# Hybrid attention transformer block with a top-4 mixture of experts

A Trainium2 kernel in raw Bass, and a series of changes to it. Each change is traced through the code, then its result is given.

The kernel runs one block over 256 tokens of width 1024: a norm, softmax heads with forget gates beside gated linear attention heads, an output projection, a router, 32 experts with four per token, and a final norm. The sync engine streams weights through an eight-slot ring, whose reuse is paced by `unit_used` and whose arrival is counted per slot. The tensor engine multiplies into eight PSUM banks, the scalar engine does activations and copies, and the vector engine does elementwise work and the residual adds. Experts run in groups of four inside a device loop, each on 64 gathered token slots, and further levels run only when an expert has more than 64 tokens. Named semaphores with absolute counts order every hand-over between engines.

## The inputs

The reference program's inputs, by name, type and shape:

~~~text
x: float32 [1, 256, 1024]
norm1_g: float32 [1, 1024]
w_in: float32 [1, 1024, 3096]
fox_f_bias: float32 [1, 8]
gla_gate_up: float32 [1, 16, 256]
gla_gate_bias: float32 [1, 256]
gla_norm_g: float32 [1, 128]
w_out: float32 [1, 1024, 1024]
norm2_g: float32 [1, 1024]
router_w: float32 [1, 1024, 32]
router_b: float32 [1, 32]
exp_w_in: float32 [1, 32, 1024, 2048]
exp_b_in: float32 [1, 32, 2048]
exp_w_out: float32 [1, 32, 1024, 1024]
exp_b_out: float32 [1, 32, 1024]
final_g: float32 [1024]
~~~

## The kernel

This version passes the check below. Parts that the changes do not touch are left out, as marked.

~~~python
import concourse.bass as bass
from concourse import mybir
from contextlib import ExitStack
FP32 = mybir.dt.float32
INT32 = mybir.dt.int32
UINT32 = mybir.dt.uint32
ALU = mybir.AluOpType
ACT = mybir.ActivationFunctionType
AX = mybir.AxisListType
P = 128
D = 1024
S = 256
KD = D // P
TT = S // P
CHUNK = 64
NCH = S // CHUNK
FH, FD = 8, 64
FW = FH * FD
GH, GK, GV = 4, 64, 128
GKW, GVW = GH * GK, GH * GV
RANK, TAU = 16, 16.0
E, TOPK, DFF = 32, 4, 1024
KF = DFF // P
LIMIT, ALPHA, EPS = 7.0, 1.702, 1e-5
NEG = -1e30
C_FQ, C_FK, C_FV = 0, FW, 2 * FW
C_FF = 3 * FW
C_GQ = C_FF + FH
C_GK = C_GQ + GKW
C_GV = C_GK + GKW
C_LOW = C_GV + GVW
C_OUT = C_LOW + RANK
NSM = FH + RANK
SLOTS = 64
LEVELS = S // SLOTS
RING = 8
UW = 4096
MIX_UNITS = 8
EX_UNITS = 6
GROUP = 4
GROUPS = E // GROUP
FILLS = GROUP * EX_UNITS // RING
LEVEL_FILLS = FILLS * GROUPS
def build(nc, x, norm1_g, w_in, fox_f_bias, gla_gate_up, gla_gate_bias, gla_norm_g, w_out,
          norm2_g, router_w, router_b, exp_w_in, exp_b_in, exp_w_out, exp_b_out, final_g, out):
    ctx = ExitStack()
    with ctx:
        def sb(name, shape, dt=FP32):
            return ctx.enter_context(nc.sbuf_tensor(name, shape, dt))
        def sem(name):
            return ctx.enter_context(nc.semaphore(name))
# ... lines 52 to 82 left out
        ARENA = 13568
        arena = sb("arena", [P, ARENA])
        def area(start, n, parts=P):
            return arena[0:parts, start:start + n]
# ... lines 87 to 100 left out
        ZN, ZR = TT * GKW, 32
# ... lines 102 to 107 left out
        gsig = area(0, 1024).rearrange("p (b n) -> p b n", b=TT)
        osq = area(1024, 1024).rearrange("p (q g n) -> p q g n", q=2, g=4)
        fsum = sb("fsum", [P, TT, FH])
        glowT = area(12032, S, RANK + 1)
        aug_r = sb("aug_r", [P, S])[:]
        decay = sb("decay", [P, 2, NCH])
        smax = sb("smax", [P, FH, TT])
        rsum = sb("rsum", [P, FH, TT])
        rinv = sb("rinv", [P, FH, TT])
        xT = area(2048, 512).rearrange("p (k s) -> p k s", k=KD)
        pick = area(2560, 128).rearrange("p (b s) -> p b s", b=TT)
        gated = area(2688, 256).rearrange("p (b s) -> p b s", b=TT)
        gatedT = area(2944, 256).rearrange("p (b t) -> p b t", b=TT)
        this_e = area(3200, SLOTS, E)
        hg, hl, sig, act_h, y = (area(3456 + 512 * n, 512) for n in range(5))
        actT = area(6016, 512).rearrange("p (c s) -> p c s", c=4)
        hit4 = area(7808, TOPK * E)
        gfin = area(9216, 1024)
        bout = area(10240, 1024, E)
        bin_rows = area(11264, 2048, E)
        junk = [area(3456 + 1024 * b, 1024) for b in range(TT)]
        def mix_block(k):
            return (k + 4) % 8
        ps = ctx.enter_context(nc.psum_tensor("ps", [P, 8, 512], FP32))
        slot_loaded = [sem(f"slot_loaded{s}") for s in range(RING)]
        x_in = [sem(f"x_in{b}") for b in range(TT)]
        names = """unit_used vecs_in half_loaded small_in gate_in bin_in route_in broute_in bout_in gfin_in out_done
            const_ready const_step dve_step act_step
            xrms_ready normed_ready xT_ps vecT_ps vec_ready nT_ready
            small_ps
            fq_sb fk_sb fv_sb gq_sb gk_sb gv_sb gout_sb
            glowT_sb gate_ps zabs_ready zlog_ready flog_ready flogT_ps flogT_sb log_ready
            cum_ps aug_ready suffix_ps suffix_ready total_ps decay_ready
            score_ps score_masked exp_ready prob_ready probT_ps probT_sb fox_ps fox_sb
            kdec_ready upd_ps state_ready o_ps osq_ready osum_ready orms_ready sg_ready gla_ready glaT_ps glaT_sb
            proj_ps resid_ready hrms_ready hT_ps hT_ready logit_ps
            nmax_ready lexp_ready chosen_ready combine_ready
            rank_ps count_ready combT_ps cleared gate0_ps
            picked gather_ps xT_ready this_ready gates_ps hg_ready sig_ready act_ready
            actT_ps actT_sb y_sb gated_ready gatedT_ps gatedT_sb scat_ps scat_added
            squares_ready final_step final_ready""".split()
        s = {n: sem(n) for n in names}
        block = ctx.enter_context(nc.Block())
        w_in_v = w_in[0].rearrange("(k p) n -> p k n", p=P)
        w_out_v = w_out[0].rearrange("(k p) n -> p k n", p=P)
        x_v = x[0].rearrange("(b p) d -> b p d", p=P)
        out_v = out[0].rearrange("(b p) d -> b p d", p=P)
        ewi_v = exp_w_in[0].rearrange("e (k p) n -> e p k n", p=P)
        ewo_v = exp_w_out[0].rearrange("e (k p) n -> e p k n", p=P)
        def slot(n, inner):
            return ring[:, n % RING, :].rearrange("p (k n) -> p k n", n=inner)
        @block.sync
        def _(sp):
            sp.dma_start(resid[:, 0, :], x_v[0]).then_inc(x_in[0], 16)
            sp.dma_start(resid[:, 1, :], x_v[1]).then_inc(x_in[1], 16)
            for row, vec in ((0, norm1_g), (8, norm2_g), (16, gla_norm_g)):
                sp.dma_start(vec_rows[row:row + vec.shape[1] // P, :],
                             vec[0].rearrange("(k p) -> k p", p=P)).then_inc(s["vecs_in"], 16)
            small = {1: ((w_small[:, :, 0:FH], w_in_v[:, :, C_FF:C_FF + FH], "small_in"),
                         (w_small[:, :, FH:NSM], w_in_v[:, :, C_LOW:C_LOW + RANK], "small_in")),
                     2: ((fbias[ZR:ZR + FH, :], fox_f_bias.rearrange("a h -> h a"), "gate_in"),
                         (w_gate[0:RANK, :], gla_gate_up[0], "gate_in"),
                         (w_gate[RANK:RANK + 1, :], gla_gate_bias, "gate_in")),
                     4: ((w_route[:], router_w[0].rearrange("(k p) e -> p k e", p=P), "route_in"),
                         (b_route[:], router_b.broadcast_to([P, E]), "broute_in"))}
            sp.dma_start(slot(0, 512)[:, :, 0:256], w_in_v[:, :, C_FQ:C_FQ + 256])\
                .then_inc(s["half_loaded"], 16)
            sp.dma_start(slot(0, 512)[:, :, 256:512], w_in_v[:, :, C_FQ + 256:C_FQ + 512])\
                .then_inc(slot_loaded[0], 16)
            for u, c in enumerate((C_FQ, C_FK, C_FV, C_GQ, C_GV, C_OUT)):
                if u:
                    sp.dma_start(slot(u, 512), w_in_v[:, :, c:c + 512])\
                        .then_inc(slot_loaded[u], 16)
                for dst, src, done in small.get(u, ()):
                    sp.dma_start(dst, src).then_inc(s[done], 16)
            for u in range(2):
                sp.dma_start(slot(6 + u, D), w_out_v[:, 4 * u:4 * u + 4, :])\
                  .then_inc(slot_loaded[6 + u], 16)
            def load_level(level):
                with sp.Fori(0, GROUPS) as i:
                    for c in range(GROUP * EX_UNITS):
                        j, part = divmod(c, EX_UNITS)
                        e = i * GROUP + j
                        used = MIX_UNITS + c + 1 - RING
                        sp.wait_ge(s["unit_used"],
                                   (level * GROUPS + i) * (GROUP * EX_UNITS) + used)
                        if part < 4:
                            src = ewi_v[e, :, 2 * part:2 * part + 2, :]
                            dst = slot(c, 2 * DFF)
                        else:
                            src = ewo_v[e, :, 4 * (part - 4):4 * (part - 4) + 4, :]
                            dst = slot(c, D)
                        sp.dma_start(dst, src).then_inc(slot_loaded[c % RING], 16)
            load_level(0)
            sp.wait_ge(s["count_ready"], 1)
            most = sp.value_load(n_max_i[0:1, 0:1], min_val=0, max_val=S)
            with sp.If(most > SLOTS):
                with sp.Fori(1, LEVELS) as level:
                    with sp.If(most > level * SLOTS):
                        load_level(level)
            for b in range(TT):
                for half, c in enumerate((slice(0, 512), slice(512, D))):
                    sp.wait_ge(s["final_ready"], 2 * b + half + 1)
                    sp.dma_start(out_v[b, :, c], normed[:, b, c]).then_inc(s["out_done"], 16)
            sp.wait_ge(s["out_done"], 16 * 2 * TT)
        @block.gpsimd
        def _(pool):
            def ready(ins):
                ins.then_inc(s["const_ready"], 1)
            steps = 0
            def link(ins):
                nonlocal steps
                steps += 1
                ins.then_inc(s["const_step"], 1)
            link(nc.gpsimd.memset(eps[:], EPS))
            link(nc.gpsimd.memset(ident[:], 0.0))
            link(nc.gpsimd.memset(upto[:], 1.0))
            link(nc.gpsimd.memset(before[:], 1.0))
            link(nc.gpsimd.memset(mask[:], 0.0))
            link(nc.gpsimd.memset(later[:], 1.0 / TAU))
            link(nc.gpsimd.memset(in_chunk[:], 1.0 / TAU))
            link(nc.gpsimd.memset(aug_l, 0.0))
            link(nc.gpsimd.memset(aug_r, 0.0))
            pool.wait_ge(s["const_step"], steps)
            ready(nc.gpsimd.affine_select(ident[:], ident[:], pattern=[[-1, P]],
                                          compare_op=ALU.not_equal, fill=1.0, base=0,
                                          channel_multiplier=1))
            ready(nc.gpsimd.memset(glowT, 1.0))
            ready(nc.gpsimd.affine_select(upto[:, 0:P], upto[:, 0:P], pattern=[[1, P]],
                                          compare_op=ALU.is_ge, fill=0.0, base=0,
                                          channel_multiplier=-1))
            link(nc.gpsimd.affine_select(later[:], later[:], pattern=[[-1, P]],
                                         compare_op=ALU.is_ge, fill=0.0, base=-1,
                                         channel_multiplier=1))
            pool.wait_ge(s["const_step"], steps)
            ready(nc.gpsimd.affine_select(later[:, 0:CHUNK], later[:, 0:CHUNK],
                                          pattern=[[0, CHUNK]], compare_op=ALU.is_ge, fill=0.0,
                                          base=CHUNK - 1, channel_multiplier=-1))
            ready(nc.gpsimd.affine_select(in_chunk[:, 0:1], in_chunk[:, 0:1], pattern=[[0, 1]],
                                          compare_op=ALU.is_ge, fill=0.0, base=CHUNK - 1,
                                          channel_multiplier=-1))
            ready(nc.gpsimd.affine_select(in_chunk[:, 1:2], in_chunk[:, 1:2], pattern=[[0, 1]],
                                          compare_op=ALU.is_ge, fill=0.0, base=-CHUNK,
                                          channel_multiplier=1))
            ready(nc.gpsimd.affine_select(mask[:, P:S], mask[:, P:S], pattern=[[-1, P]],
                                          compare_op=ALU.is_ge, fill=NEG, base=0,
                                          channel_multiplier=1))
            for n, base in enumerate((0, 32, 65, 97)):
                if n:
                    pool.wait_ge(s["const_step"], steps)
                link(nc.gpsimd.affine_select(aug_l, aug_l, pattern=[[-2, FH // 2], [0, S]],
                                             compare_op=ALU.not_equal, fill=1.0, base=-base,
                                             channel_multiplier=1))
            for base, fill in ((31, 1.0), (63, 0.0), (95, 1.0)):
                pool.wait_ge(s["const_step"], steps)
                link(nc.gpsimd.affine_select(aug_r, aug_r, pattern=[[0, S]],
                                             compare_op=ALU.is_ge, fill=fill, base=base,
                                             channel_multiplier=-1))
            pool.wait_ge(s["const_step"], steps)
            ready(nc.gpsimd.affine_select(before[:], before[:], pattern=[[1, P]],
                                          compare_op=ALU.is_ge, fill=0.0, base=-1,
                                          channel_multiplier=-1))
            ready(nc.gpsimd.iota(slot_int[:], pattern=[[0, 2], [1, SLOTS]], base=1,
                                 channel_multiplier=0))
        CONSTS = 9
        @block.tensor
        def _(pe):
            def mm(o, l, r, start, stop, **kw):
                return nc.tensor.matmul(o, l, r, start=start, stop=stop, **kw)
            def arrived(u):
                pe.wait_ge(slot_loaded[u % RING], 16 * (u // RING + 1))
            def col_major(w, outs):
                for m, o in enumerate(outs):
                    for k in range(KD):
                        last = mm(o, w[:, k, m * P:(m + 1) * P], nT[:, k, :], k == 0, k == KD - 1)
                return last
            def tok_major(w, width, outs):
# ... lines 285 to 288 left out
                return last
            def used(ins):
                ins.then_inc(s["unit_used"], 1)
            pe.wait_ge(s["const_ready"], 1)
            pe.wait_ge(s["vecs_in"], 48)
            nc.tensor.transpose(ps[:, 4, 0:17], vec_rows, ident[0:17, 0:17])\
              .then_inc(s["vecT_ps"], 1)
            for b in range(TT):
                pe.wait_ge(s["normed_ready"], b + 1)
                for k in range(KD):
                    last = nc.tensor.transpose(ps[:, 2 * b + k // 4, (k % 4) * P:(k % 4 + 1) * P],
                                               normed[:, b, k * P:(k + 1) * P], ident[:])
                    if k % 4 == 3:
                        last.then_inc(s["xT_ps"], 1)
            pe.wait_ge(s["nT_ready"], 4)
            pe.wait_ge(s["half_loaded"], 16)
            col_major(slot(0, 512), [ps[:, 0, m * S:(m + 1) * S] for m in range(2)])
            arrived(0)
            used(col_major(slot(0, 512)[:, :, 256:512],
                           [ps[:, 1, m * S:(m + 1) * S] for m in range(2)]))
            arrived(1)
            used(col_major(slot(1, 512), [ps[:, 2 + m // 2, (m % 2) * S:(m % 2 + 1) * S]
                                          for m in range(4)]))
            pe.wait_ge(s["small_in"], 32)
            for k in range(KD):
                mm(ps[0:RANK, 4, 0:S], w_small[:, k, FH:NSM], nT[:, k, :], k == 0, k == KD - 1)
                last = mm(ps[ZR:ZR + FH, 4, 0:S], w_small[:, k, 0:FH], nT[:, k, :],
                          k == 0, k == KD - 1)
            last.then_inc(s["small_ps"], 1)
            arrived(2)
# ... lines 319 to 335 left out
            def running_sums():
                pe.wait_ge(s["flog_ready"], 1)
                for b in range(TT):
                    last = mm(ps[:, 7, b * FH:(b + 1) * FH], fgate[:, b * P:(b + 1) * P],
                              ident[ZR:ZR + FH, ZR:ZR + FH], True, True)
                last.then_inc(s["flogT_ps"], 1)
                pe.wait_ge(s["log_ready"], 1)
                for b in range(TT):
                    last = mm(ps[:, 5, b * GKW:(b + 1) * GKW], later[:],
                              zlog[:, b * GKW:(b + 1) * GKW], True, True)
                last.then_inc(s["suffix_ps"], 1)
                for m in range(2):
                    for b in range(TT):
                        last = mm(ps[:, 6, m * NCH + 2 * b:m * NCH + 2 * b + 2],
                                  zlog[:, b * GKW + m * P:b * GKW + (m + 1) * P],
                                  in_chunk[:], True, True)
                last.then_inc(s["total_ps"], 1)
                pe.wait_ge(s["flogT_sb"], 1)
                for b in range(TT):
                    for row in (0, 32, 64, 96):
                        last = mm(ps[row:row + FH, 4, b * P:S], fsum[:, b, :], upto[:, 0:S - b * P],
                                  b == 0, b == TT - 1)
                last.then_inc(s["cum_ps"], 1)
            pe.wait_ge(s["const_ready"], CONSTS)
            running_sums()
            def scores(pair):
                if pair:
                    pe.wait_ge(s["score_masked"], 2 * pair)
                for b, c, n in ((0, 0, P), (1, P, S)):
                    for lhs, rhs in ((qT[:, pair], kT[:, pair]), (aug_l[:, pair], aug_r)):
                        for par in range(2):
                            lo = par * FD
                            last = mm(ps[:, par, c:c + n], lhs[lo:lo + FD, b * P:(b + 1) * P],
                                      rhs[lo:lo + FD, 0:n], rhs is not aug_r, rhs is aug_r)
                            if rhs is aug_r and b == TT - 1:
                                last.then_inc(s["score_ps"], 1)
            def transpose_probs(pair):
                for h in (2 * pair, 2 * pair + 1):
                    pe.wait_ge(s["prob_ready"], h + 1)
                    if pair:
                        pe.wait_ge(s["probT_sb"], h - 1)
                    for part in range(3):
                        last = nc.tensor.transpose(ps[:, 4 + h % 2, part * P:(part + 1) * P],
                                                   att[:, 1, h % 2, part * P:(part + 1) * P], ident[:])
                    last.then_inc(s["probT_ps"], 1)
            def weigh_values(pair):
                if pair:
                    pe.wait_ge(s["fox_sb"], pair)
                pe.wait_ge(s["probT_sb"], 2 * pair + 2)
                for b in range(TT):
                    for par in range(2):
                        h, lo = 2 * pair + par, par * FD
                        o = ps[lo:lo + FD, 6, (pair % 2) * S + b * P:(pair % 2 + 1) * S]
                        last = mm(o, fv[:, b, h * FD:(h + 1) * FD],
                                  att[:, 2, par, b * S:b * P + S], b == 0, b == TT - 1)
                        if b == TT - 1:
                            last.then_inc(s["fox_ps"], 1)
            def output_gate(b, ks):
                for k in ks:
                    last = mm(ps[:, 7, :], nT[:, k, b * P:(b + 1) * P], slot(5, 512)[:, k, :],
                              k == 0, k == KD - 1)
                return last
            quarters = [(2 * b + odd, 2 * m + par) for b in range(TT) for m in range(GH // 2)
                        for odd in range(2) for par in range(2)]
            def state_updates():
                pe.wait_ge(s["kdec_ready"], 1)
# ... lines 402 to 448 left out
            pe.wait_ge(s["fox_sb"], 3)
            pe.wait_ge(s["score_masked"], FH)
            for half in range(2):
                out_proj(0, half, range(0, 3))
            weigh_values(3)
            pe.wait_ge(s["probT_sb"], FH)
            for half in range(2):
                out_proj(1, half, range(0, 3))
# ... lines 457 to 475 left out
            def route(b, half):
                pe.wait_ge(s["hT_ready"], 2 * b + half + 1)
                for k in range(4 * half, 4 * half + 4):
                    last = mm(ps[:, 4 * b, 0:E], nT[:, k, b * P:(b + 1) * P], w_route[:, k, :],
                              k == 0, k == KD - 1)
                if half:
                    last.then_inc(s["logit_ps"], 1)
# ... lines 483 to 491 left out
            route(0, 0)
            transpose_h(1, 0)
            route(0, 1)
            used(out_proj(1, 1, range(4, 8)))
            route(1, 0)
            transpose_h(1, 1)
            route(1, 1)
            def gather(n):
                pe.wait_ge(s["picked"], n + 1)
                for k in range(KD):
                    for b in range(TT):
                        last = mm(ps[:, 3, k * SLOTS:(k + 1) * SLOTS],
                                  normed[:, b, k * P:(k + 1) * P], pick[:, b, :],
                                  b == 0, b == TT - 1)
                last.then_inc(s["gather_ps"], 1)
            def add_biases(n):
                pe.wait_ge(s["this_ready"], n + 1)
                for bank in range(2):
                    for half in range(2):
                        mm(ps[half * SLOTS:(half + 1) * SLOTS, bank, :], this_e,
                           bin_rows[:, (2 * bank + half) * 512:(2 * bank + half + 1) * 512],
                           True, False)
            pe.wait_ge(s["bin_in"], 16)
            add_biases(0)
            pe.wait_ge(s["chosen_ready"], 2)
# ... lines 517 to 519 left out
            mm(ps[0:1, 2, 2 * E:3 * E], upto[:, P:P + 1], chosen[:, 0, :], True, False)
            mm(ps[0:1, 2, 2 * E:3 * E], upto[:, P:P + 1], chosen[:, 1, :], False, True)\
                .then_inc(s["rank_ps"], 1)
            gather(0)
            pe.wait_ge(s["combine_ready"], 2)
            for lo in (0, SLOTS):
                for b in range(TT):
                    last = mm(ps[lo:lo + E, 5, b * P:(b + 1) * P], combine[:, b, :], ident[:],
                              True, True)
            last.then_inc(s["combT_ps"], 1)
            def hidden(n, turn, c, parts):
                if parts[0] == 0:
                    pe.wait_ge(s["xT_ready"], n + 1)
                for part in parts:
                    u = c + part
                    pe.wait_ge(slot_loaded[u % RING], turn * (16 * FILLS) + 16 * (u // RING + 2))
                    w = slot(u, 2 * DFF)
                    for kk in range(2):
                        k = 2 * part + kk
                        for bank in range(2):
                            for half in range(2):
                                last = mm(ps[half * SLOTS:(half + 1) * SLOTS, bank, :], xT[:, k, :],
                                          w[:, kk, (2 * bank + half) * 512:
                                            (2 * bank + half + 1) * 512], False, k == KD - 1)
                            if k == KD - 1 and bank == 0:
                                last.then_inc(s["gates_ps"], 1)
                    used(last)
            def transpose_act(n):
                pe.wait_ge(s["act_ready"], n + 1)
                for c in range(4):
                    last = nc.tensor.transpose(ps[:, 4, c * P:(c + 1) * P],
                                               act_h[:, c * P:(c + 1) * P], ident[:])
                last.then_inc(s["actT_ps"], 1)
            def transpose_gates(n):
                pe.wait_ge(s["gated_ready"], n + 1)
                for b in range(TT):
                    last = nc.tensor.transpose(ps[:, 5, b * P:(b + 1) * P], gated[:, b, :], ident[:])
                last.then_inc(s["gatedT_ps"], 1)
            def project_back(n, turn, c, parts):
                pe.wait_ge(s["actT_sb"], n + 1)
                for part in parts:
# ... lines 561 to 570 left out
                    used(last)
            def scatter(m, b, banks):
                if b == 0:
                    pe.wait_ge(s["y_sb"], m + 1)
                    pe.wait_ge(s["gatedT_sb"], m + 1)
                for half in range(2):
                    lo = half * SLOTS
                    last = mm(ps[:, banks + half, :], gatedT[lo:lo + SLOTS, b, :],
                              y[lo:lo + SLOTS, :], True, True)
                last.then_inc(s["scat_ps"], 1)
            def run_level(level):
                with pe.Fori(0, GROUPS) as i:
                    turn = level * GROUPS + i
                    for j in range(GROUP):
                        n = turn * GROUP + j
                        m = n + level
                        if j < GROUP - 1:
                            hidden(n, turn, EX_UNITS * j, range(4))
                            gather(n + 1)
                        else:
                            hidden(n, turn, EX_UNITS * j, range(3))
                            gather(n + 1)
                            hidden(n, turn, EX_UNITS * j, range(3, 4))
                        scatter(m, 0, 6)
                        transpose_act(n)
                        transpose_gates(n)
                        if j < GROUP - 1:
                            add_biases(n + 1)
                        else:
                            project_back(n, turn, EX_UNITS * j, range(1))
                        pe.wait_ge(s["scat_added"], 2 * m + 1)
                        scatter(m, 1, 6)
                        if j < GROUP - 1:
                            project_back(n, turn, EX_UNITS * j, range(2))
                        else:
                            project_back(n, turn, EX_UNITS * j, range(1, 2))
                            add_biases(n + 1)
                m = (level + 1) * (E + 1) - 1
                pe.wait_ge(s["scat_added"], 2 * m)
                scatter(m, 0, 6)
                scatter(m, 1, 4)
# ... lines 612 to 619 left out
        def _(act):
            def dma(dst, src, done, **kw):
                act.dma_start(dst, src, **kw).then_inc(s[done], 16)
            A = nc.scalar.activation
            steps = 0
            def link(ins):
                nonlocal steps
                steps += 1
                ins.then_inc(s["act_step"], 1)
                act.wait_ge(s["act_step"], steps)
            def rms(col, width, done):
                A(col, col, ACT.Sqrt, scale=1.0 / width, bias=eps[:]).then_inc(s[done], 1)
# ... lines 632 to 639 left out
            A(qT, ps[:, 0:2, :].rearrange("p a (m t) -> p (a m) t", m=2), ACT.Copy,
              scale=FD ** -0.5).then_inc(s["fq_sb"], 1)
            act.wait_ge(s["unit_used"], 2)
            A(kT, ps[:, 2:4, :].rearrange("p a (m t) -> p (a m) t", m=2), ACT.Copy)\
                .then_inc(s["fk_sb"], 1)
            act.wait_ge(s["small_ps"], 1)
            act.wait_ge(s["const_ready"], 2)
            A(glowT[0:RANK, :], ps[0:RANK, 4, 0:S], ACT.Copy).then_inc(s["glowT_sb"], 1)
            act.wait_ge(s["unit_used"], 3)
            A(fv, ps[:, 0:2, :], ACT.Copy).then_inc(s["fv_sb"], 1)
            act.wait_ge(s["unit_used"], 4)
            A(gqT, ps[:, 2, :].rearrange("p (m t) -> p m t", m=2), ACT.Copy,
# ... lines 652 to 659 left out
            act.wait_ge(s["unit_used"], 5)
            A(gv, ps[:, 0:2, :], ACT.Copy).then_inc(s["gv_sb"], 1)
            act.wait_ge(s["suffix_ps"], 1)
            A(sfx, ps[:, 5, :].rearrange("p (b n) -> p b n", b=TT), ACT.Exp)\
# ... lines 664 to 675 left out
            def copy_probsT(h):
                act.wait_ge(s["probT_ps"], h + 1)
                if h >= 2:
                    act.wait_ge(s["fox_ps"], h - 1)
                A(att[:, 2, h % 2, :], ps[:, 4 + h % 2, 0:3 * P], ACT.Copy)\
                    .then_inc(s["probT_sb"], 1)
            def copy_fox(pair):
                act.wait_ge(s["fox_ps"], 2 * pair + 2)
                A(mixT[:, mix_block(pair), :], ps[:, 6, (pair % 2) * S:(pair % 2 + 1) * S], ACT.Copy)\
                    .then_inc(s["fox_sb"], 1)
            def pair_of(step, pair):
                for h in (2 * pair, 2 * pair + 1):
                    step(h)
            pair_of(exps, 0)
            act.wait_ge(s["gate0_ps"], 1)
            A(gout[:, 0, :], ps[:, 7, :], ACT.Copy).then_inc(s["gout_sb"], 1)
            pair_of(copy_probsT, 0)
            pair_of(exps, 1)
# ... lines 694 to 699 left out
            act.wait_ge(s["unit_used"], 6)
            A(gout[:, 1, :], ps[:, 7, :], ACT.Copy).then_inc(s["gout_sb"], 1)
            act.wait_ge(s["o_ps"], 1)
            for par in range(2):
# ... lines 704 to 721 left out
                act.wait_ge(s["nmax_ready"], b + 1)
                A(combine[:, b, :], logits[:, b, :], ACT.Exp, bias=stat[:, b:b + 1])\
                    .then_inc(s["lexp_ready"], 1)
            act.wait_ge(s["cleared"], 1)
            act.wait_ge(s["bout_in"], 16)
            for half in range(2):
                ins = A(y[half * SLOTS:half * SLOTS + E, :], bout[:, half * 512:(half + 1) * 512],
                        ACT.Copy)
            ins.then_inc(s["y_sb"], 1)
            act.wait_ge(s["combT_ps"], 1)
            for lo in (0, SLOTS):
                ins = A(gatedT[lo:lo + E], ps[lo:lo + E, 5, 0:S].rearrange("p (b t) -> p b t", b=TT),
                        ACT.Copy)
            ins.then_inc(s["gatedT_sb"], 1)
            def run_level(level):
                with act.Fori(0, GROUPS) as i:
                    turn = level * GROUPS + i
                    for j in range(GROUP):
                        n = turn * GROUP + j
                        act.wait_ge(s["hg_ready"], n + 1)
                        A(sig, hg, ACT.Sigmoid, scale=ALPHA).then_inc(s["sig_ready"], 1)
                        act.wait_ge(s["actT_ps"], n + 1)
                        A(actT, ps[:, 4, :].rearrange("p (c s) -> p c s", c=4), ACT.Copy)\
                            .then_inc(s["actT_sb"], 1)
                        act.wait_ge(s["gatedT_ps"], n + 1)
                        act.wait_ge(s["scat_ps"], 2 * (n + level) + 2)
                        A(gatedT, ps[:, 5, 0:S].rearrange("p (b t) -> p b t", b=TT), ACT.Copy)\
                            .then_inc(s["gatedT_sb"], 1)
                        act.wait_ge(s["unit_used"], MIX_UNITS + (n + 1) * EX_UNITS)
                        A(y, ps[:, 2, :], ACT.Copy).then_inc(s["y_sb"], 1)
                A(warm[:], eps[:], ACT.Sqrt)
                m = (level + 1) * (E + 1) - 1
                for b in range(TT):
                    act.wait_ge(s["scat_added"], 2 * m + b + 1)
                    A(junk[b], resid[:, b, :], ACT.Square, accum_out=sq8[:, 12 + b:13 + b])\
                        .then_inc(s["squares_ready"], 1)
                act.wait_ge(s["squares_ready"], level * TT + TT)
                A(warm[:], eps[:], ACT.Sqrt)
# ... lines 760 to 768 left out
        def _(dve):
            V = nc.vector
            chain = {"base": 0, "n": 0}
            def link(ins):
                chain["n"] += 1
                ins.then_inc(s["dve_step"], 1)
                dve.wait_ge(s["dve_step"], chain["base"] + chain["n"])
            def publish(ins, name, value):
                ins.then_inc(s[name], 1)
                dve.wait_ge(s[name], value)
            for b in range(TT):
                dve.wait_ge(s["xrms_ready"], b + 1)
                link(V.reciprocal(sq8[:, 2 + b:3 + b], sq8[:, b:b + 1]))
                V.tensor_scalar(normed[:, b, :], resid[:, b, :], sq8[:, 2 + b:3 + b], None,
                                ALU.mult).then_inc(s["normed_ready"], 1)
            dve.wait_ge(s["vecT_ps"], 1)
            link(V.tensor_copy(vec_col[:], ps[:, 4, 0:17]))
            for b in range(TT):
                for q in range(2):
                    dve.wait_ge(s["xT_ps"], 2 * b + q + 1)
                    V.tensor_tensor(nT[:, 4 * q:4 * q + 4, b * P:(b + 1) * P],
                                    ps[:, 2 * b + q, :].rearrange("p (k t) -> p k t", k=4),
                                    vec_col[:, 4 * q:4 * q + 4].unsqueeze(2).broadcast_to([P, 4, P]),
                                    ALU.mult).then_inc(s["nT_ready"], 1)
            def size_of(z, absolute):
                V.scalar_tensor_tensor(absolute, z, -1.0, z, ALU.mult, ALU.max)\
                    .then_inc(s["zabs_ready"], 1)
# ... lines 796 to 826 left out
            dve.wait_ge(s["gk_sb"], 1)
            V.tensor_tensor(gk, gk, sfx, ALU.mult).then_inc(s["kdec_ready"], 1)
            def mask_max(h):
                dve.wait_ge(s["score_ps"], h + 1)
# ... lines 831 to 840 left out
            def divide(h):
# ... lines 842 to 845 left out
                V.tensor_scalar(att[:, 1, h % 2, P:3 * P], att[:, 1, h % 2, P:3 * P],
                                rinv[:, h, 1:2], None, ALU.mult).then_inc(s["prob_ready"], 1)
            def softmax_pair(pair):
                mask_max(2 * pair)
                mask_max(2 * pair + 1)
                divide(2 * pair)
                divide(2 * pair + 1)
# ... lines 853 to 888 left out
            for b in range(TT):
                dve.wait_ge(s["glaT_ps"], b + 1)
                V.tensor_scalar(mixT[:, 0:4, b * P:(b + 1) * P],
                                ps[:, 6 + b, :].rearrange("p (h t) -> p h t", h=GH),
                                vec_col[:, 16:17], None, ALU.mult).then_inc(s["glaT_sb"], 1)
            V.memset(y, 0.0)
            V.memset(gatedT, 0.0).then_inc(s["cleared"], 1)
# ... lines 896 to 903 left out
            def h_transposed(b, half):
                dve.wait_ge(s["hT_ps"], 2 * b + half + 1)
                q = 4 * half
                V.tensor_tensor(nT[:, q:q + 4, b * P:(b + 1) * P],
                                ps[:, 2 + 4 * b + half, :].rearrange("p (k t) -> p k t", k=4),
                                vec_col[:, 8 + q:12 + q].unsqueeze(2).broadcast_to([P, 4, P]),
                                ALU.mult).then_inc(s["hT_ready"], 1)
            def second_norm(b):
                dve.wait_ge(s["hrms_ready"], b + 1)
                link(V.reciprocal(sq8[:, 10 + b:11 + b], sq8[:, 8 + b:9 + b]))
                V.tensor_scalar(normed[:, b, :], resid[:, b, :], sq8[:, 10 + b:11 + b], None,
                                ALU.mult)
# ... lines 916 to 931 left out
            def set_biases(e):
                V.tensor_copy(this_e, row_of[:, bass.ds(e, 1)].broadcast_to([E, SLOTS]))\
                    .then_inc(s["this_ready"], 1)
            set_biases(0)
            add_residual(0, 0)
# ... lines 937 to 949 left out
            rk = rank[:, :, 0:E]
            link(V.scalar_tensor_tensor(rk, ps[:, 2, 0:2 * E].rearrange("p (b e) -> p b e", b=TT),
                                        1.0, chosen[:], ALU.add, ALU.mult))
            def make_pick(e):
                for b in range(TT):
                    ins = V.tensor_scalar(pick[:, b, :], slot_id[:, 0:SLOTS], rank[:, b, bass.ds(e, 1)], None,
                                          ALU.is_equal)
                ins.then_inc(s["picked"], 1)
            def take_gathered(n):
                dve.wait_ge(s["gather_ps"], n + 1)
                V.tensor_tensor(xT, ps[:, 3, :].rearrange("p (k s) -> p k s", k=KD),
                                vec_col[:, 8:16].unsqueeze(2).broadcast_to([P, KD, SLOTS]),
                                ALU.mult).then_inc(s["xT_ready"], 1)
            make_pick(0)
            link(V.tensor_scalar(rank[:, :, E:E + 1], rank[:, :, 0:1], float(-SLOTS), None, ALU.add))
            for b in range(TT):
                dve.wait_ge(s["lexp_ready"], b + 1)
                link(V.tensor_tensor(combine[:, b, :], combine[:, b, :], chosen[:, b, :], ALU.mult))
                link(V.tensor_reduce(stat[:, 2 + b:3 + b], combine[:, b, :], axis=AX.X, op=ALU.add))
                link(V.reciprocal(stat[:, 4 + b:5 + b], stat[:, 2 + b:3 + b]))
                publish(V.tensor_scalar(combine[:, b, :], combine[:, b, :], stat[:, 4 + b:5 + b],
                                        None, ALU.mult), "combine_ready", b + 1)
# ... lines 972 to 979 left out
            def glu(n):
                dve.wait_ge(s["gates_ps"], n + 1)
                V.tensor_scalar(hg, ps[:, 0, :], LIMIT, None, ALU.min).then_inc(s["hg_ready"], 1)
                dve.wait_ge(s["unit_used"], MIX_UNITS + n * EX_UNITS + 4)
                link(V.tensor_scalar(hl, ps[:, 1, :], -LIMIT, LIMIT, ALU.max, ALU.min))
                link(V.scalar_tensor_tensor(hl, hl, 1.0, hg, ALU.add, ALU.mult))
                dve.wait_ge(s["sig_ready"], n + 1)
                V.tensor_tensor(act_h, hl, sig, ALU.mult).then_inc(s["act_ready"], 1)
            def add_back(m, b, banks):
                dve.wait_ge(s["scat_ps"], 2 * m + b + 1)
                return V.tensor_tensor(resid[:, b, :], resid[:, b, :],
                                       ps[:, banks:banks + 2, :].rearrange("p a n -> p (a n)"),
                                       ALU.add).then_inc(s["scat_added"], 1)
            PRE = chain["n"]
            TURN_STEPS = GROUP * 2
            def run_level(level):
                with dve.Fori(0, GROUPS) as i:
                    turn = level * GROUPS + i
                    chain["base"], chain["n"] = turn * TURN_STEPS + level + PRE, 0
                    dve.wait_ge(s["dve_step"], chain["base"])
                    for j in range(GROUP):
                        n = turn * GROUP + j
                        e = i * GROUP + j
                        make_pick(e + 1)
                        glu(n)
                        set_biases(e + 1)
                        set_gates(n, e)
                        add_back(n + level, 0, 6)
                        take_gathered(n + 1)
                        add_back(n + level, 1, 6)
                    assert chain["n"] == TURN_STEPS
                m = (level + 1) * (E + 1) - 1
                add_back(m, 0, 6)
                add_back(m, 1, 4)
            dve.wait_ge(s["count_ready"], 1)
            most = dve.value_load(n_max_i[0:1, 0:1], min_val=0, max_val=S)
            run_level(0)
            with dve.If(most > SLOTS):
                with dve.Fori(1, LEVELS) as level:
                    with dve.If(most > level * SLOTS):
                        dve.wait_ge(s["scat_added"], level * (2 * E + 2))
                        dve.wait_ge(s["squares_ready"], level * TT)
                        V.tensor_scalar(rank[:], rank[:], float(-SLOTS), None, ALU.add)\
                            .then_inc(s["dve_step"], 1)
                        V.memset(y, 0.0).then_inc(s["y_sb"], 1)
                        V.memset(gatedT, 0.0).then_inc(s["gatedT_sb"], 1)
                        run_level(level)
            dve.wait_ge(s["gfin_in"], 16)
            dve.wait_ge(s["hrms_ready"], TT + 1)
            V.reciprocal(sq8[:, 14:16], sq8[:, 12:14]).then_inc(s["final_step"], 1)
            dve.wait_ge(s["final_step"], 1)
            for b in range(TT):
                for c in (slice(0, 512), slice(512, D)):
                    V.scalar_tensor_tensor(normed[:, b, c], resid[:, b, c], sq8[:, 14 + b:15 + b],
                                           gfin[:, c], ALU.mult, ALU.mult)\
                        .then_inc(s["final_ready"], 1)
_INS = ["x", "norm1_g", "w_in", "fox_f_bias", "gla_gate_up", "gla_gate_bias", "gla_norm_g", "w_out",
        "norm2_g", "router_w", "router_b", "exp_w_in", "exp_b_in", "exp_w_out", "exp_b_out", "final_g"]
def kernel(**inputs):
    import numpy as np
    import concourse.bacc as bacc
    from concourse import mybir as mb
    from concourse.bass_utils import run_bass_kernel_spmd
    nc = bacc.Bacc("TRN2", target_bir_lowering=False, num_devices=1)
    arrays, args = {}, []
    for name in _INS:
        a = np.ascontiguousarray(inputs[name])
        arrays[f"in_{name}"] = a
        args.append(nc.dram_tensor(f"in_{name}", a.shape, mb.dt.from_np(a.dtype),
                                   kind="ExternalInput").ap())
    o = nc.dram_tensor("out", (1, 256, 1024), mb.dt.float32, kind="ExternalOutput").ap()
    build(nc, *args, o)
    r = run_bass_kernel_spmd(nc, [arrays], core_ids=[0])
    return r.results[0]["out"]
~~~

## The check

Each version is built for the chip and then run in the instruction-level simulator with its race detector on. The run must end, and the outputs must be finite and agree with the reference within bounds. A version can fail by a data race (a PSUM bank conflict among them), a semaphore race, a deadlock, NaN or inf, wrong values, a read of memory that it has not written, or a refusal by the build. The simulator fills memory that was never written with NaN and refuses most reads of bytes that still belong to an earlier tile.

## Change 1, to the kernel above

~~~diff
--- before.py
+++ after.py
@@ -114,7 +114,8 @@
         smax = sb("smax", [P, FH, TT])
         rsum = sb("rsum", [P, FH, TT])
         rinv = sb("rinv", [P, FH, TT])
-        xT = area(2048, 512).rearrange("p (k s) -> p k s", k=KD)
+        gathered = area(6528, 512)
+        xT = area(2048, 512).rearrange("p (c h s) -> p c h s", c=4, h=2)
         pick = area(2560, 128).rearrange("p (b s) -> p b s", b=TT)
         gated = area(2688, 256).rearrange("p (b s) -> p b s", b=TT)
         gatedT = area(2944, 256).rearrange("p (b t) -> p b t", b=TT)
@@ -143,7 +144,7 @@
             proj_ps resid_ready hrms_ready hT_ps hT_ready logit_ps
             nmax_ready lexp_ready chosen_ready combine_ready
             rank_ps count_ready combT_ps cleared gate0_ps
-            picked gather_ps xT_ready this_ready gates_ps hg_ready sig_ready act_ready
+            picked gather_ps gather_sb gatherT_ps xT_ready this_ready gates_ps hg_ready sig_ready act_ready
             actT_ps actT_sb y_sb gated_ready gatedT_ps gatedT_sb scat_ps scat_added
             squares_ready final_step final_ready""".split()
         s = {n: sem(n) for n in names}
@@ -498,12 +499,17 @@
             route(1, 1)
             def gather(n):
                 pe.wait_ge(s["picked"], n + 1)
-                for k in range(KD):
-                    for b in range(TT):
-                        last = mm(ps[:, 3, k * SLOTS:(k + 1) * SLOTS],
-                                  normed[:, b, k * P:(k + 1) * P], pick[:, b, :],
-                                  b == 0, b == TT - 1)
+                for b in range(TT):
+                    for half in range(2):
+                        last = mm(ps[half * SLOTS:(half + 1) * SLOTS, 3, :], pick[:, b, :],
+                                  normed[:, b, half * 512:(half + 1) * 512], b == 0, b == TT - 1)
                 last.then_inc(s["gather_ps"], 1)
+            def transpose_gathered(n):
+                pe.wait_ge(s["gather_sb"], n + 1)
+                for c in range(4):
+                    last = nc.tensor.transpose(ps[:, 3, c * P:(c + 1) * P],
+                                               gathered[:, c * P:(c + 1) * P], ident[:])
+                last.then_inc(s["gatherT_ps"], 1)
             def add_biases(n):
                 pe.wait_ge(s["this_ready"], n + 1)
                 for bank in range(2):
@@ -527,6 +533,7 @@
                     last = mm(ps[lo:lo + E, 5, b * P:(b + 1) * P], combine[:, b, :], ident[:],
                               True, True)
             last.then_inc(s["combT_ps"], 1)
+            transpose_gathered(0)
             def hidden(n, turn, c, parts):
                 if parts[0] == 0:
                     pe.wait_ge(s["xT_ready"], n + 1)
@@ -538,7 +545,8 @@
                         k = 2 * part + kk
                         for bank in range(2):
                             for half in range(2):
-                                last = mm(ps[half * SLOTS:(half + 1) * SLOTS, bank, :], xT[:, k, :],
+                                last = mm(ps[half * SLOTS:(half + 1) * SLOTS, bank, :],
+                                          xT[:, k % 4, k // 4, :],
                                           w[:, kk, (2 * bank + half) * 512:
                                             (2 * bank + half + 1) * 512], False, k == KD - 1)
                             if k == KD - 1 and bank == 0:
@@ -593,6 +601,7 @@
                             hidden(n, turn, EX_UNITS * j, range(3, 4))
                         scatter(m, 0, 6)
                         transpose_act(n)
+                        transpose_gathered(n + 1)
                         transpose_gates(n)
                         if j < GROUP - 1:
                             add_biases(n + 1)
@@ -728,6 +737,10 @@
                 ins = A(y[half * SLOTS:half * SLOTS + E, :], bout[:, half * 512:(half + 1) * 512],
                         ACT.Copy)
             ins.then_inc(s["y_sb"], 1)
+            def copy_gathered(n):
+                act.wait_ge(s["gather_ps"], n + 1)
+                A(gathered, ps[:, 3, :], ACT.Copy).then_inc(s["gather_sb"], 1)
+            copy_gathered(0)
             act.wait_ge(s["combT_ps"], 1)
             for lo in (0, SLOTS):
                 ins = A(gatedT[lo:lo + E], ps[lo:lo + E, 5, 0:S].rearrange("p (b t) -> p b t", b=TT),
@@ -740,6 +753,7 @@
                         n = turn * GROUP + j
                         act.wait_ge(s["hg_ready"], n + 1)
                         A(sig, hg, ACT.Sigmoid, scale=ALPHA).then_inc(s["sig_ready"], 1)
+                        copy_gathered(n + 1)
                         act.wait_ge(s["actT_ps"], n + 1)
                         A(actT, ps[:, 4, :].rearrange("p (c s) -> p c s", c=4), ACT.Copy)\
                             .then_inc(s["actT_sb"], 1)
@@ -956,10 +970,11 @@
                                           ALU.is_equal)
                 ins.then_inc(s["picked"], 1)
             def take_gathered(n):
-                dve.wait_ge(s["gather_ps"], n + 1)
-                V.tensor_tensor(xT, ps[:, 3, :].rearrange("p (k s) -> p k s", k=KD),
-                                vec_col[:, 8:16].unsqueeze(2).broadcast_to([P, KD, SLOTS]),
-                                ALU.mult).then_inc(s["xT_ready"], 1)
+                dve.wait_ge(s["gatherT_ps"], n + 1)
+                V.tensor_tensor(xT, ps[:, 3, :].rearrange("p (c h s) -> p c h s", c=4, h=2),
+                                vec_col[:, 8:16].rearrange("p (h c) -> p c h", h=2).unsqueeze(3)
+                                .broadcast_to([P, 4, 2, SLOTS]), ALU.mult)\
+                    .then_inc(s["xT_ready"], 1)
             make_pick(0)
             link(V.tensor_scalar(rank[:, :, E:E + 1], rank[:, :, 0:1], float(-SLOTS), None, ALU.add))
             for b in range(TT):
~~~

The change makes pick the stationary operand of gather, so rows land slot-major, and adds copy_gathered and transpose_gathered to turn them back before xT is formed. Two things are to be checked: whether xT[:, k % 4, k // 4, :] holds the feature block that hidden pairs with weight rows k, and whether gather_ps, gather_sb, gatherT_ps and picked order every use of bank 3 and gathered.

In gather, half h puts feature h * 512 + f of slot s on partition h * 64 + s, column f of bank 3. The halves occupy different quadrants, so each start=True clears only its own bits. transpose_gathered turns 128 columns at a time, so column c * 128 + h * 64 + s holds, on partition p, feature (4h + c) * 128 + p. Block k = 4h + c is read back as `xT[:, k % 4, k // 4, :]`, and the `p (h c) -> p c h` view of vec_col scales it by the gain of the same k.

Per expert, picked, gather_ps, gather_sb, gatherT_ps and xT_ready each rise by one, in that chain. gather(n + 1) is issued after hidden(n) has waited for xT_ready at n + 1, so take_gathered(n) has left bank 3. copy_gathered(n + 1) waits for that gather, and matmuls complete in order, so the transposes of n have read gathered. The next make_pick follows a take_gathered that waited for gatherT_ps, which comes after the gather that read pick.

Verdict: it passes the check.

Result: the version passed the check.

## Change 2, on top of change 1

~~~diff
--- before.py
+++ after.py
@@ -970,11 +970,10 @@
                                           ALU.is_equal)
                 ins.then_inc(s["picked"], 1)
             def take_gathered(n):
-                dve.wait_ge(s["gatherT_ps"], n + 1)
-                V.tensor_tensor(xT, ps[:, 3, :].rearrange("p (c h s) -> p c h s", c=4, h=2),
-                                vec_col[:, 8:16].rearrange("p (h c) -> p c h", h=2).unsqueeze(3)
-                                .broadcast_to([P, 4, 2, SLOTS]), ALU.mult)\
-                    .then_inc(s["xT_ready"], 1)
+                dve.wait_ge(s["gather_ps"], n + 1)
+                V.tensor_tensor(xT, ps[:, 3, :].rearrange("p (k s) -> p k s", k=KD),
+                                vec_col[:, 8:16].unsqueeze(2).broadcast_to([P, KD, SLOTS]),
+                                ALU.mult).then_inc(s["xT_ready"], 1)
             make_pick(0)
             link(V.tensor_scalar(rank[:, :, E:E + 1], rank[:, :, 0:1], float(-SLOTS), None, ALU.add))
             for b in range(TT):
@@ -1026,9 +1025,9 @@
                 m = (level + 1) * (E + 1) - 1
                 add_back(m, 0, 6)
                 add_back(m, 1, 4)
+            run_level(0)
             dve.wait_ge(s["count_ready"], 1)
             most = dve.value_load(n_max_i[0:1, 0:1], min_val=0, max_val=S)
-            run_level(0)
             with dve.If(most > SLOTS):
                 with dve.Fori(1, LEVELS) as level:
                     with dve.If(most > level * SLOTS):
@@ -1044,10 +1043,8 @@
             V.reciprocal(sq8[:, 14:16], sq8[:, 12:14]).then_inc(s["final_step"], 1)
             dve.wait_ge(s["final_step"], 1)
             for b in range(TT):
-                for c in (slice(0, 512), slice(512, D)):
-                    V.scalar_tensor_tensor(normed[:, b, c], resid[:, b, c], sq8[:, 14 + b:15 + b],
-                                           gfin[:, c], ALU.mult, ALU.mult)\
-                        .then_inc(s["final_ready"], 1)
+                V.scalar_tensor_tensor(normed[:, b, :], resid[:, b, :], sq8[:, 14 + b:15 + b], gfin,
+                                       ALU.mult, ALU.mult).then_inc(s["final_ready"], 1)
 _INS = ["x", "norm1_g", "w_in", "fox_f_bias", "gla_gate_up", "gla_gate_bias", "gla_norm_g", "w_out",
         "norm2_g", "router_w", "router_b", "exp_w_in", "exp_b_in", "exp_w_out", "exp_b_out", "final_g"]
 def kernel(**inputs):
~~~

The change returns take_gathered to its gather_ps wait and (k s) view, moves the vector engine's value_load after run_level(0), and writes each final block of normed with one instruction. Two things are to be checked: whether bank 3 holds the transposed rows, in the layout of xT, when take_gathered reads it, and whether final_ready reaches every value that the sync engine waits for.

In the version this starts from, gather(n) leaves slot-major rows in bank 3 and raises gather_ps to n + 1. The scalar engine's copy_gathered(n) waits for exactly that and reads `ps[:, 3, :]`. Only after gather_sb does transpose_gathered(n) write the transposed rows and raise gatherT_ps. take_gathered(n) now has `dve.wait_ge(s["gather_ps"], n + 1)`, so for n = 0 both readers are released by the same count of 1.

The vector engine has no wait on gather_sb there, and copy_gathered has no wait on xT_ready, so two engines read bank 3, partitions 0 to 127, unordered. The Trainium skill's page "PSUM — Partial Sum Buffer" counts two reads of one bank and quadrant as a collision. The layout is wrong as well: what is read is not yet transposed.

For final_ready, the shortened loop gives TT = 2 increments, while `sp.wait_ge(s["final_ready"], 2 * b + half + 1)` asks for up to 4, so the sync engine would stall at 3. That lies after all experts; bank 3 is hit at expert 0.

Verdict: it fails with a data race.

Result: the version failed with a data race.

~~~text
PsumBankConflict: PSUM bank conflict (core 0): Activation READ(ps) and the earlier DVE READ(ps) both use PSUM bank 3, partitions 0-31, and nothing orders them: the earlier instruction is DVE instruction #151 and engine Activation is only synchronized with DVE instructions through #141. Two engines may not access one 2048-byte PSUM bank within the same 32-partition quadrant at the same time, reads included and whether or not their bytes overlap (here partitions 0-127 on DVE and 0-127 on Activation): the bank is one single-ported RAM per partition and the hardware does not arbitrate. On trn2 the NEFF runs to completion and NRT reports TRAINIUM_NC_ERROR_TYPE_PSUM_COLLISION (NRT_EXEC_COMPLETED_WITH_ERR, code 1004), a colliding read can return corrupted data and a colliding Activation or DVE write is mostly dropped; measured for every pairing of a PE write, an Activation read or write and a DVE read or write in one block, clean across quadrants and across banks. Order the two with a semaphore wait, or put them on different banks. (neuron-cc's scheduler fences such pairs, in a pass concourse does not run; Tile serializes the accesses to each PSUM bank.)
[cut]
~~~

## Change 3, to the kernel above

~~~diff
--- before.py
+++ after.py
@@ -351,10 +351,9 @@
                                   in_chunk[:], True, True)
                 last.then_inc(s["total_ps"], 1)
                 pe.wait_ge(s["flogT_sb"], 1)
-                for b in range(TT):
-                    for row in (0, 32, 64, 96):
-                        last = mm(ps[row:row + FH, 4, b * P:S], fsum[:, b, :], upto[:, 0:S - b * P],
-                                  b == 0, b == TT - 1)
+                for row in (0, 32, 64, 96):
+                    mm(ps[row:row + FH, 4, 0:S], fsum[:, 0, :], upto[:], True, False)
+                    last = mm(ps[row:row + FH, 4, P:S], fsum[:, 1, :], upto[:, 0:P], False, True)
                 last.then_inc(s["cum_ps"], 1)
             pe.wait_ge(s["const_ready"], CONSTS)
             running_sums()
@@ -381,15 +380,13 @@
             def weigh_values(pair):
                 if pair:
                     pe.wait_ge(s["fox_sb"], pair)
-                pe.wait_ge(s["probT_sb"], 2 * pair + 2)
-                for b in range(TT):
-                    for par in range(2):
-                        h, lo = 2 * pair + par, par * FD
-                        o = ps[lo:lo + FD, 6, (pair % 2) * S + b * P:(pair % 2 + 1) * S]
-                        last = mm(o, fv[:, b, h * FD:(h + 1) * FD],
-                                  att[:, 2, par, b * S:b * P + S], b == 0, b == TT - 1)
-                        if b == TT - 1:
-                            last.then_inc(s["fox_ps"], 1)
+                for h in (2 * pair, 2 * pair + 1):
+                    pe.wait_ge(s["probT_sb"], h + 1)
+                    lo = (h % 2) * FD
+                    o = ps[lo:lo + FD, 6, (pair % 2) * S:(pair % 2 + 1) * S]
+                    mm(o, fv[:, 0, h * FD:(h + 1) * FD], att[:, 2, h % 2, 0:S], True, False)
+                    mm(o[:, P:S], fv[:, 1, h * FD:(h + 1) * FD], att[:, 2, h % 2, S:S + P],
+                       False, True).then_inc(s["fox_ps"], 1)
             def output_gate(b, ks):
                 for k in ks:
                     last = mm(ps[:, 7, :], nT[:, k, b * P:(b + 1) * P], slot(5, 512)[:, k, :],
~~~

The change reorders the matmuls of running_sums by row group and those of weigh_values by head, with a probT_sb wait per head. Two things are to be checked: whether each start=True matmul in banks 4 and 6 leaves the partial sums of other open groups intact, and whether the probT_sb, fox_ps and fox_sb counts still guard att[:, 2] and bank 6 for each head.

In running_sums each output has FH = 8 partitions, at rows 0, 32, 64 and 96 of bank 4: four separate quadrants. The Trainium skill's page "PSUM — Partial Sum Buffer" states that a starting matmul clears bits over its bank only in the quadrants it writes. The start at row 32 therefore leaves row 0 alone, and in each row the second matmul adds onto columns 128 to 255, whose bits the first set. In weigh_values head parity picks partitions 0-63 or 64-127 of bank 6, again separate quadrants. A start clears bits in the other pair's columns too, but that pair's sums are complete and their data stays.

copy_probsT(h) raises probT_sb to h + 1, which is what head h waits for before reading `att[:, 2, h % 2, 0:S]`. fox_ps rises once per head in head order, so `act.wait_ge(s["fox_ps"], h - 1)` proves head h - 2 has finished with that buffer. copy_fox(pair) still needs 2 * pair + 2, both heads, and fox_sb at pair + 1 holds the next pair off bank 6 until that read ends.

Verdict: it passes the check.

Result: the version passed the check.

## Change 4, to the kernel above

~~~diff
--- before.py
+++ after.py
@@ -301,11 +301,8 @@
                     if k % 4 == 3:
                         last.then_inc(s["xT_ps"], 1)
             pe.wait_ge(s["nT_ready"], 4)
-            pe.wait_ge(s["half_loaded"], 16)
-            col_major(slot(0, 512), [ps[:, 0, m * S:(m + 1) * S] for m in range(2)])
             arrived(0)
-            used(col_major(slot(0, 512)[:, :, 256:512],
-                           [ps[:, 1, m * S:(m + 1) * S] for m in range(2)]))
+            used(col_major(slot(0, 512), [ps[:, m // 2, (m % 2) * S:(m % 2 + 1) * S] for m in range(4)]))
             arrived(1)
             used(col_major(slot(1, 512), [ps[:, 2 + m // 2, (m % 2) * S:(m % 2 + 1) * S]
                                           for m in range(4)]))
~~~

The change replaces the two col_major calls on slot 0, one per half, by a single call after arrived(0), and drops the half_loaded wait. Two things are to be checked: whether the four outputs in banks 0 and 1 keep the layout and the unit_used count on which the qT copy relies, and whether arrived(0) covers both DMAs that fill slot 0.

col_major takes weight columns m * P to (m + 1) * P for output m. With four outputs, `ps[:, m // 2, (m % 2) * S:(m % 2 + 1) * S]` puts m = 0, 1 in bank 0 and m = 2, 3 in bank 1, at columns 0 and 256. The qT copy reads `ps[:, 0:2, :].rearrange("p a (m t) -> p (a m) t", m=2)`, which is blocks 0 to 3 in that order. The single used call raises unit_used to 1 on the last matmul.

Slot 0 is filled by two DMAs from the sync queue: columns 0:256 count on half_loaded, then columns 256:512 count on slot_loaded[0], where arrived(0) waits for 16. Each has 128 partitions as its slowest dim on both sides, so each runs on all 16 DMA engines. The Trainium skill's page "DMA: Bandwidth & Descriptors" states that a completion increment lands only after every earlier write of its engine. Sixteen increments from the second DMA thus cover the first DMA's writes on every engine. The refill of slot 0 waits for unit_used at 1.

Verdict: it passes the check.

Result: the version passed the check.
